# A change to a kernel

A Trainium2 kernel in raw Bass. Each change is traced through the code before it is run; then its result is given, and at the end why.

## The inputs

From the reference program:

~~~python
D_MODEL = 2048
BATCH = 1
SEQ = 256
DEPTH = 2
CHUNK = 64
RET_WIDTH = D_MODEL // 2
RET_HEADS = 4
RET_HEAD_DIM = RET_WIDTH // RET_HEADS
ROPE_BASE = 10000.0
RET_GN_EPS = 1e-5
RWKV_WIDTH = D_MODEL - RET_WIDTH
RWKV_HEAD_DIM = 64
RWKV_HEADS = RWKV_WIDTH // RWKV_HEAD_DIM
RWKV_LN_EPS = 64e-5
DECAY_RANK = _rwkv_lora_rank(1.8, 0.5)
ICLR_RANK = _rwkv_lora_rank(1.8, 0.5)
VRES_RANK = _rwkv_lora_rank(1.3, 0.5)
GATE_RANK = _rwkv_lora_rank(0.6, 0.8)
RET_IN = 4 * RET_WIDTH
RWKV_IN = 3 * RWKV_WIDTH + DECAY_RANK + ICLR_RANK + GATE_RANK
EVEN_IN = RET_IN + RWKV_IN
LRU_WIDTH = D_MODEL
LRU_BLOCK = 256
LRU_BLOCKS = LRU_WIDTH // LRU_BLOCK
CONV_WIDTH = 4
LRU_C = 8.0
D_FF = 4 * D_MODEL
NORM_EPS = 1e-6
N_EVEN = (DEPTH + 1) // 2
N_ODD = DEPTH // 2
kernel_name = 'hybrid_retention_rwkv7_rglru_trunk'
~~~

The reference program's inputs, by name, type and shape:

~~~text
x: float32 [1, 256, 2048]
ev_norm: float32 [1, 2048]
ev_w_in: float32 [1, 2048, 7456]
ev_w_out: float32 [1, 2048, 2048]
rw_mu: float32 [1, 3360]
rw_w0: float32 [1, 1024]
rw_w2: float32 [1, 64, 1024]
rw_a0: float32 [1, 1024]
rw_a2: float32 [1, 64, 1024]
rw_g2: float32 [1, 160, 1024]
rw_k_k: float32 [1, 1024]
rw_k_a: float32 [1, 1024]
rw_r_k: float32 [1, 16, 64]
rw_lnx_w: float32 [1, 1024]
rw_lnx_b: float32 [1, 1024]
rw_v0: float32 [0, 1024]
rw_v1: float32 [0, 1024, 32]
rw_v2: float32 [0, 32, 1024]
od_norm: float32 [1, 2048]
od_w_in: float32 [1, 2048, 4096]
od_conv_w: float32 [1, 4, 2048]
od_conv_b: float32 [1, 2048]
od_gx_w: float32 [1, 8, 256, 256]
od_gx_b: float32 [1, 2048]
od_ga_w: float32 [1, 8, 256, 256]
od_ga_b: float32 [1, 2048]
od_lam: float32 [1, 2048]
od_w_out: float32 [1, 2048, 2048]
ff_norm: float32 [2, 2048]
ff_w1: float32 [2, 2048, 8192]
ff_w2: float32 [2, 8192, 2048]
final_norm: float32 [2048]
~~~

## The kernel

This version passes the check below. Parts that the changes do not touch are left out, as marked.

~~~python
from contextlib import ExitStack
import concourse.bass as bass
from concourse import mybir
ALU = mybir.AluOpType
ACT = mybir.ActivationFunctionType
AX_X = mybir.AxisListType.X
F32 = mybir.dt.float32
F32R = mybir.dt.float32r
P = 128
T = 256
HALVES = T // P
D = 2048
KT = D // P
WIDE = 512
# ... lines 15 to 21 left out
RW_BLOCKS = 8
# ... lines 23 to 35 left out
for _name, _n in (("mu", 27), ("w0", 8), ("a0", 8), ("k_k", 8), ("k_a", 8), ("r_k", 8), ("lnx_w", 8), ("lnx_b", 8),
# ... lines 37 to 40 left out
CIDENT, CONES, CLEVEL = 0, 128, 256
# ... lines 42 to 48 left out
def trunk(nc, x_in, params, consts, cossin, rdecay, ev_w_in, ev_w_out, rw_w2, rw_a2, rw_g2, od_w_in, gx_w, ga_w,
          od_w_out, ff_w1, ff_w2, final_norm, out):
    ctx = ExitStack()
    with ctx:
# ... lines 53 to 55 left out
        def sem(name):
            if name not in sems:
                sems[name] = ctx.enter_context(nc.semaphore(name))
            return sems[name]
# ... lines 60 to 66 left out
        class Region:
            def __init__(self, at):
                self.at = at
            def __call__(self, name, shape, dt=F32):
                t = nc.alloc_sbuf_tensor_at(name, shape, dt, offset=slab_start + self.at)
                self.at += nbytes(shape)
                assert self.at <= SLAB, (name, self.at)
                return t
        lasting = Region(0)
        x = lasting("x", [P, HALVES, D])
        xT_both = lasting("xT_both", [P, KT, 2, T], F32R)
        xT_hi, xT_lo = xT_both[:, :, 0, :], xT_both[:, :, 1, :]
        raw = lasting("raw", [P, RING, KU, WIDE])
        w_hi = lasting("w_hi", [P, RING, KU, WIDE], F32R)
        w_lo = lasting("w_lo", [P, RING, KU, WIDE], F32R)
        HALF = KT // 2 * T * 4
# ... lines 83 to 88 stand in the diff
        lam = lasting("lam", [P, 6, KT])
        stg = lasting("stg", [P, 2, HALVES, WIDE])
        junk = lasting("junk", [P, WIDE])
        rstd_row = lasting("rstd_row", [P, T])
        ident = con[:, CIDENT:CIDENT + P]
        at_a = Region(low)
        hidA_hi, hidA_lo = (at_a(n, [P, KT // 2, T], F32R) for n in ("hidA_hi", "hidA_lo"))
        at_b = Region(low + 4 * HALF)
        hidB_hi, hidB_lo = (at_b(n, [P, KT // 2, T], F32R) for n in ("hidB_hi", "hidB_lo"))
        early = Region(low)
        ret_tok = early("ret_tok", [P, 8, HALVES, WIDE])
        z = early("z", [P, 3 * RW_BLOCKS, T])
        rw = Region(early.at)
        lora_in = rw("lora_in", [P, 4, T])
        lora_w = rw("lora_w", [P, 3, P])
        half_bias = rw("half_bias", [P, 2, RW_BLOCKS])
        rw_matrices = rw.at
# ... lines 106 to 120 left out
        after_levels = Region(rw.at + CHUNK * NCHUNK * 4)
# ... lines 122 to 126 left out
        scaled = after_levels("scaled", [P, CHUNK])
        assert after_levels.at <= rw.at
        assert rw.at <= rw_matrices + 25088
        rw.at = rw_matrices + 25088
# ... lines 131 to 136 stand in the diff
        scores = rt("scores", [P, 2, HALVES, T])
        rstat, rmean, rdev = (rw("rstat", [P, HALVES, 6]), rw("rmean", [P, RET_HEADS, HALVES, 2]),
                              rw("rdev", [P, RET_HEADS, HALVES]))
        od_a = Region(low)
        gate_a = od_a("gate_a", [P, KT, T])
        od_b = Region(low + 4 * HALF)
        gate_x = od_b("gate_x", [P, KT, T])
        x_rest = Region(low + 2 * HALF)
# ... lines 145 to 148 left out
        acc_pair = [ctx.enter_context(nc.psum_tensor(f"acc_pair{i}", [P, 2, WIDE], F32)) for i in range(2)]
        acc = [acc_pair[i // 2][:, i % 2, :] for i in range(4)]
        tp_pair = [ctx.enter_context(nc.psum_tensor(f"tp_pair{i}", [P, 2, WIDE], F32)) for i in range(2)]
# ... lines 152 to 170 left out
        def wait_count(eng, s, value):
            if not isinstance(value, int) or value > 0:
# ... lines 173 to 177 left out
        def split_hi(act, n, j, wide=WIDE):
            act.wait_ge(raw_landed[j % RING], 16 * (2 * n + j // RING + 1))
            wait_count(act, unit_used, 8 * n + j - RING + 1)
            act.activation(w_hi[:, j % RING, :, 0:wide], raw[:, j % RING, :, 0:wide], ACT.Copy).then_inc(hi_ready, 1)
        def split_lo(dve, n, j, wide=WIDE):
            dve.wait_ge(hi_ready, 8 * n + j + 1)
            dve.tensor_tensor(w_lo[:, j % RING, :, 0:wide], raw[:, j % RING, :, 0:wide],
                              w_hi[:, j % RING, :, 0:wide], ALU.subtract).then_inc(lo_ready, 1)
        def multiply_part(pe, n, part, lhs, bank, wide=WIDE):
# ... lines 187 to 189 left out
            hi, lo = lhs(kt)
            o, tok = acc[2 * bank + h][:, 0:wide], slice(h * P, (h + 1) * P)
            wh, wl = w_hi[:, j % RING, kt % KU, 0:wide], w_lo[:, j % RING, kt % KU, 0:wide]
            nc.tensor.matmul(o, hi[:, tok], wh, start=(kt == 0), stop=False)
            nc.tensor.matmul(o, hi[:, tok], wl, start=False, stop=False)
            last = nc.tensor.matmul(o, lo[:, tok], wh, start=False, stop=(kt == KT - 1))
            if part % 4 == 3:
                last.then_inc(unit_used, 1)
        def four(bank):
            return acc[2 * bank], acc[2 * bank + 1], tp[2 * bank], tp[2 * bank + 1]
# ... lines 200 to 219 left out
        def multiply_last_half(pe, n, lhs, bank, h):
            for kt in range(KT // 2, KT):
                j = kt // KU
                pe.wait_ge(lo_ready, 8 * n + j + 1)
                hi, lo = lhs(kt)
                o, tok = acc[2 * bank + h][:, :], slice(h * P, (h + 1) * P)
                wh, wl = w_hi[:, j % RING, kt % KU, :], w_lo[:, j % RING, kt % KU, :]
                nc.tensor.matmul(o, hi[:, tok], wh, start=False, stop=False)
                nc.tensor.matmul(o, hi[:, tok], wl, start=False, stop=False)
                last = nc.tensor.matmul(o, lo[:, tok], wh, start=False, stop=(kt == KT - 1))
            last.then_inc(sem("half_done"), 1)
        def multiply_unit(pe, n, j, lhs, bank, wide=WIDE):
# ... lines 232 to 239 left out
        def pe_group(pe, g, lhs, prev=None, side=None):
            if g["free"]:
                pe.wait_ge(*g["free"])
            for j in range(UNITS):
# ... lines 244 to 251 left out
                elif g.get("halves") and j >= UNITS // 2:
                    if j == UNITS - 1:
                        for h in range(HALVES):
# ... lines 255 to 335 left out
        def act_squares(act, g, col):
            for h in range(HALVES):
# ... lines 338 to 341 left out
                wait_count(act, ssq_done, HALVES * g["xs"] + h)
# ... lines 343 to 347 left out
        def dve_variance_of_x(dve, g):
            dve.wait_ge(ssq_done, HALVES * (g["xs"] + 1))
# ... lines 350 to 352 left out
        def act_after_transpose(act, g):
            b = g["bank"]
            if g["post"] == "x" and g.get("summed", True):
                if not g.get("loaded"):
                    act_squares(act, g, g["col"])
                if g["transposed"]:
                    act.wait_ge(t_done[b], g["tused"] + 1)
                    for c in range(4):
                        kt = g["col"] // P + c
                        act.activation(xT_hi[:, kt, :], tp[2 * b + c // 2][:, (c % 2) * T:(c % 2 + 1) * T], ACT.Copy,
                                       scale=pcol(g["gain"], kt)).then_inc(t_hi, 1)
# ... lines 364 to 374 left out
                    last = dve.tensor_tensor(xs, acc[2 * g["bank"] + h][:, :], xs, ALU.add)
# ... lines 376 to 382 left out
        def dve_after_transpose(dve, g):
# ... lines 384 to 394 left out
            if g["post"] == "square":
                hi, lo = (hidA_hi, hidA_lo) if g["g"] < 2 else (hidB_hi, hidB_lo)
# ... lines 397 to 403 left out
        def dve_finish_norm(dve, g, late=False):
# ... lines 405 to 407 left out
        def step(role, eng, g, w, row0, col0, lhs, prev, side=None):
# ... lines 409 to 437 left out
        def mlp_group(c, q, g, gain):
# ... lines 439 to 443 left out
            k, last = g - 4, isinstance(q, int) and q == QUARTERS - 1
            at = dict(n=n + 4, tused=c["tused"], xu=c["xu"] + 4 * q, xs=c["xs"], thi=c["thi"], lhs=c["lhs"], norm=c["norm"])
            r = residual(at, k, gain, last=last)
            r["free"] = (sum_ready, 2 * (idx + g - 1)) if k < 2 else (x_updated, at["xu"] + k - 1)
# ... lines 448 to 450 left out
        def row_side(c):
            def side(role, eng, j):
                if role == "dve" and j == 7:
                    eng.wait_ge(rstd_ready, c["norm"])
                    for h in range(HALVES):
                        eng.tensor_scalar(rstd_diag[:, h, :], ident, rstd[:, h:h + 1], None, ALU.mult).then_inc(diag_ready, 1)
                elif role == "pe" and j == 6:
                    eng.wait_ge(x_updated, c["xu"])
                    eng.wait_ge(diag_ready, 2 * c["layer"] + 2)
                    for h in range(HALVES):
                        last = nc.tensor.matmul(acc[2][:, h * P:(h + 1) * P], con[:, CALL:CALL + P], rstd_diag[:, h, :],
# ... lines 462 to 464 left out
        def row_copy(c):
            def side(role, eng, j):
                if role == "act" and j == 1:
                    eng.wait_ge(row_done, c["layer"] + 1)
                    eng.activation(rstd_row[:, :], acc[2][:, 0:T], ACT.Copy).then_inc(row_ready, 1)
# ... lines 470 to 503 left out
        out_t, cen_t, csq_t, sq_t, kk_t, b_t, km_t, nrm_t = (tile(stg, i) for i in range(8))
        rho_t, em_t = junk[:, 0:T], junk[:, T:2 * T]
# ... lines 506 to 515 left out
        def rkv(i, odd):
# ... lines 517 to 519 left out
            return dict(n=1 + v, bank=1 - odd, post="z", wide=WIDE, need=None, stg=1 + v, norm=1, move=move,
                        free=None if isinstance(v, int) and v == 0 else (stg_written, 2 * v), tused=2 + odd + i,
# ... lines 522 to 524 left out
        def once(eng, name, count):
            eng.wait_ge(sem(name), count)
        class Own:
            def __init__(self, eng, name, it=0, per=0, done=0):
                self.eng, self.sem, self.base, self.per, self.k = eng, sem(name), it * per + done, per, 0
# ... lines 530 to 536 left out
        R_BLOCK, K_BLOCK, V_BLOCK = 0, RW_BLOCKS, 2 * RW_BLOCKS
        def chunks(t):
            return t.rearrange("p (c t) -> p c t", c=NCHUNK)
        def by_chunk(t):
            return t.rearrange("p (b a n) -> p b a n", b=2, a=2)
        def in_chunks(t):
            return t.rearrange("p (c n) -> p c n", c=NCHUNK)
        def over_chunks(col, wide=P):
            return con[:, col:col + wide].rearrange("p (o n) -> p o n", o=1).broadcast_to((P, NCHUNK, wide))
        def pcol_at(name, p):
            return par[:, bass.ds(p + COLS[name][0], 1)]
        def z_at(p, block):
            return z[:, bass.ds(p + block, 1), :].rearrange("p o t -> p (o t)")
        def mix_difference(dve, own, dst, src, rows=P):
            dve.tensor_tensor(dst[0:rows, 1:T], src[0:rows, 0:T - 1], src[0:rows, 1:T], ALU.subtract).then_inc(own, 1)
# ... lines 552 to 565 left out
        def rwkv_prepare_dve(dve):
            for i, name in enumerate(("w0", "a0")):
                c0 = COLS[name][0]
                dve.tensor_scalar(half_bias[:, i, :], par[:, c0:c0 + RW_BLOCKS], 0.5, None, ALU.mult)\
# ... lines 570 to 574 left out
            for i, (dst, dif, n) in enumerate(zip((out_t, cen_t, csq_t), (rho_t, em_t, bon_t), rows)):
                once(dve, "lora_difference", 2 * i + 2)
                mu = par[0:n, COLS["mu"][0] + 24 + i:COLS["mu"][0] + 25 + i]
                dve.scalar_tensor_tensor(dst[0:n], dif[0:n], mu, z_lora[0:n, i, :], ALU.mult, ALU.add)\
                   .then_inc(sem("lora_mixed"), 1)
        def rwkv_prepare_act(act):
            once(act, "rw_zeroed", 7)
            once(act, "lora_mixed", 3)
            done = sem("lora_inputs")
            act.activation(lora_in[0:64, 0, :], out_t[0:64], ACT.Tanh).then_inc(done, 1)
            act.activation(lora_in[64:128, 1, :], out_t[64:128], ACT.Copy).then_inc(done, 1)
            act.activation(lora_in[:, 2, :], cen_t, ACT.Sigmoid).then_inc(done, 1)
            act.activation(lora_in[0:32, 3, :], csq_t[0:32], ACT.Sigmoid).then_inc(done, 1)
            once(act, "half_bias_ready", 2)
        def dve_front_mix(dve, q, early=False):
            if early:
                temps = tuple(level_a[:, 3 + i, :, :, :].rearrange("p b h n -> p (b h n)") for i in range(3))
            else:
                temps = kk_t, b_t, km_t
                if not isinstance(q, int):
                    dve.wait_ge(sem("kappa_ready"), 4 * q)
                    dve.wait_ge(sem("bonus_in"), q)
            dif = sem("difference")
            for t, block in zip(temps, (K_BLOCK, R_BLOCK, V_BLOCK)):
                mix_difference(dve, dif, t, z_at(q, block))
            for i, (t, block) in enumerate(zip(temps, (K_BLOCK, R_BLOCK, V_BLOCK))):
                dve.wait_ge(dif, 6 * q + 2 * i + 2)
                dve.scalar_tensor_tensor(z_at(q, block), t, pcol_at("mu", q + block), z_at(q, block), ALU.mult, ALU.add)\
                   .then_inc(sem("mixed"), 1)
        def dve_front_decay(dve, own, q):
            dve.wait_ge(sem("tanh_ready"), 2 * q + 1)
            own(dve.tensor_scalar(thw_t, thw_t, 1.0, None, ALU.add))
            dve.tensor_tensor_scan(sum_t, con[:, CSEG:CSEG + T], thw_t, 0.0, ALU.mult, ALU.add)\
# ... lines 608 to 610 left out
        def dve_front_key(dve, own, q):
            dve.wait_ge(sem("mixed"), 3 * q + 3)
            own(dve.tensor_scalar(km_t, iclr_t, -1.0, pcol_at("k_a", q), ALU.add, ALU.mult))
            own(dve.scalar_tensor_tensor(km_t, km_t, 1.0, z_at(q, K_BLOCK), ALU.add, ALU.mult))
        def dve_front_sum(dve, q, bank=acc[0]):
            dve.wait_ge(sem("kk_sum_done"), q + 1)
# ... lines 617 to 623 left out
        def dve_front_beta(dve, own, q):
            own(dve.scalar_tensor_tensor(kk_t, z_at(q, K_BLOCK), pcol_at("k_k", q), nrm_t, ALU.mult, ALU.mult))
            own(dve.tensor_tensor(b_t, kk_t, iclr_t, ALU.mult))
            own.end()
        def dve_front_keys(dve, q):
            dve.wait_ge(sem("decay_ready"), 2 * q + 2)
            dve.tensor_tensor(beta_in[:, :, :], chunks(b_t), chunks(em_t), ALU.mult).then_inc(sem("kappa_ready"), 1)
            dve.tensor_tensor(key_in[:, :, :], chunks(km_t), chunks(em_t), ALU.mult).then_inc(sem("kappa_ready"), 1)
        def dve_front_bonus(dve, q):
            dve.scalar_tensor_tensor(sq_t, z_at(q, R_BLOCK), pcol_at("r_k", q), km_t, ALU.mult, ALU.mult)\
               .then_inc(sem("bonus_in"), 1)
        def dve_front_kappa(dve, q):
            dve.tensor_tensor(kappa_in, by_chunk(kk_t), decay[:, :, 0:CHUNK].rearrange('p (b a) n -> p b a n', a=2), ALU.mult).then_inc(sem("kappa_ready"), 1)
        def dve_front_rho(dve, q):
            dve.tensor_tensor(rho_in, by_chunk(z_at(q, R_BLOCK)), decay[:, :, 1:CHUNK + 1].rearrange('p (b a) n -> p b a n', a=2), ALU.mult)\
               .then_inc(sem("kappa_ready"), 1)
# ... lines 640 to 645 stand in the diff
                           bias=half_bias[:, 0, bass.ds(q, 1)]).then_inc(sem("tanh_ready"), 1)
            act.activation(iclr_t, rate, ACT.Tanh, scale=0.5,
                           bias=half_bias[:, 1, bass.ds(q, 1)]).then_inc(sem("tanh_ready"), 1)
        def act_front_exp(act, q):
            act.wait_ge(sem("log_decay_ready"), q + 1)
            act.activation(decay[:, :, 1:CHUNK + 1], chunks(sum_t), ACT.Exp, scale=-DECAY_C / 2).then_inc(sem("decay_ready"), 1)
            act.activation(em_t, sum_t, ACT.Exp, scale=DECAY_C / 2).then_inc(sem("decay_ready"), 1)
# ... lines 653 to 655 left out
        def act_front_v(act, q):
            act.activation(v_in[:, :, :], chunks(z_at(q, V_BLOCK)), ACT.Copy).then_inc(sem("v_ready"), 1)
        def mm(out, lhsT, rhs, first=True, last=True):
            return nc.tensor.matmul(out, lhsT, rhs, start=first, stop=last)
        def mm_heads(out, lhsT, rhs, first=True, last=True):
            for h in (slice(0, CHUNK), slice(CHUNK, P)):
                done = mm(out[h], lhsT[h], rhs[h], first, last)
            return done
        ones = con[:, CONES:CONES + P]
        eye = con[:, CEYE:CEYE + CHUNK]
        centre = con[:, CCENTRE:CCENTRE + P]
# ... lines 667 to 675 left out
        def over_items(col, wide):
            return con[:, col:col + wide].rearrange("p (a b n) -> p a b n", a=1, b=1).broadcast_to((P, 2, 2, wide))
# ... lines 678 to 687 left out
        state_banks = (acc[1][:, 0:CHUNK], acc[0][:, T:T + CHUNK], acc[1][:, 0:CHUNK])
        out_banks = tuple(tp[1 - c % 2][:, (c // 2) * CHUNK:(c // 2 + 1) * CHUNK] for c in range(NCHUNK))
        out_turned = tp_pair[0][:, ::-1, 0:P].rearrange("p a (b n) -> p b a n", b=2)
# ... lines 691 to 694 left out
        def pe_front_lora_heads(pe, q):
            pe.wait_ge(sem("front_lora_landed"), 32 * (q + 1))
            pe.wait_ge(sem("tanh_ready"), 2 * q)
            for m in (slice(0, CHUNK), slice(CHUNK, P)):
                mm(acc[1][m, 0:T], lora_w[0:CHUNK, 0, m], lora_in[0:CHUNK, 0, :])
                last = mm(tp[3][m, 0:T], lora_w[CHUNK:P, 0, m], lora_in[CHUNK:P, 1, :])
            last.then_inc(sem("lora_done"), 1)
        def pe_front_lora(pe, q, bank=acc[1]):
            pe.wait_ge(sem("front_lora_landed"), 32 * (q + 1))
            if not isinstance(q, int) or q:
                pe.wait_ge(sem("tanh_ready"), 2 * q)
            mm(bank[:, 0:T], lora_w[:, 0, :], lora_in[:, 0, :])
            mm(bank[:, T:2 * T], lora_w[:, 0, :], lora_in[:, 1, :]).then_inc(sem("lora_done"), 1)
# ... lines 708 to 727 stand in the diff
            dve.tensor_scalar(csq_t, bank[:, 0:T], 1.0 / CHUNK, RW_EPS, ALU.mult, ALU.add).then_inc(sem("variance_ready"), 1)
        def act_deviation(act, n):
            act.wait_ge(sem("variance_ready"), n + 1)
            act.activation(csq_t, csq_t, ACT.Sqrt).then_inc(sem("deviation_ready"), 1)
        def dve_inverse_deviation(dve, own, n):
            dve.wait_ge(sem("deviation_ready"), n + 1)
            own(dve.reciprocal(csq_t, csq_t))
        def dve_affine(dve, own, n):
            dve.wait_ge(sem("out_copied"), n + 1)
            own(dve.tensor_tensor(cen_t, cen_t, csq_t, ALU.mult))
            own(dve.tensor_scalar(cen_t, cen_t, pcol_at("lnx_w", n), pcol_at("lnx_b", n), ALU.mult, ALU.add))
# ... lines 739 to 741 left out
        def dve_gate(dve, own, n, bank=acc[0]):
            dve.tensor_tensor(cen_t, cen_t, bank[:, T:2 * T], ALU.mult).then_inc(sem("gated"), 1)
            own.end()
        def act_result_hi(act, n):
            act.wait_ge(sem("gated"), n + 1)
            act.activation(hidB_hi[:, bass.ds(n, 1), :].rearrange("p o t -> p (o t)"), cen_t, ACT.Copy).then_inc(sem("rw_hi"), 1)
        def dve_result_lo(dve, n):
            dve.wait_ge(sem("rw_hi"), n + 1)
            dve.tensor_tensor(hidB_lo[:, bass.ds(n, 1), :].rearrange("p o t -> p (o t)"), cen_t,
                              hidB_hi[:, bass.ds(n, 1), :].rearrange("p o t -> p (o t)"), ALU.subtract)\
               .then_inc(sem("rw_split"), 1)
            dve.wait_ge(sem("rw_split"), n + 1)
        def rwkv_pool(pool, p, gate, front, turns=None):
# ... lines 755 to 764 left out
            if front:
                pool.wait_ge(sem("lora_done"), p + 2)
                load_front_lora(pool, p + 2)
        def rwkv_dve(dve, p, norm, front):
            g, q = RET_N + p, p + 1
            own = Own(dve, "dve_own", p, 4)
            front_own = Own(dve, "front_own", q, 7)
            norm_own = Own(dve, "norm_own", p - 1, 4)
            if front and norm:
# ... lines 774 to 779 stand in the diff
            own(dve.tensor_tensor(level_a[:, 0, :, :, :], kappa_products, over_items(CFIRST, CHUNK), ALU.mult))
            dve.tensor_tensor(inv[:, :, :, :], level_a[:, 0, :, :, :], over_items(CEYE, CHUNK), ALU.add)\
               .then_inc(sem("inv_start"), 1)
            dve.wait_ge(sem("products_done"), 2 * p + 2)
            dve.tensor_tensor(by_beta[:, :, :, 0:2, :].rearrange("p b h k n -> p b h (k n)"), beta_products,
# ... lines 785 to 790 left out
            for l in range(1, LEVELS):
                dve.wait_ge(sem("y_done"), 5 * p + l)
                dve.tensor_tensor(w_inv[:, :, :, :], over_items(CEYE, CHUNK), levels_turned, ALU.subtract).then_inc(sem("w_ready"), 1)
                dve.wait_ge(sem("inv_t_done"), 5 * p + l)
                dve.tensor_copy(inv_t[:, :, :, :], inverse_turned)\
                   .then_inc(sem("inv_t_ready"), 1)
                if l == 1 and norm:
                    dve_inverse_deviation(dve, norm_own, p - 1)
                if l == 2:
# ... lines 800 to 809 stand in the diff
                    dve_front_key(dve, front_own, q)
            if front:
                dve_front_sum(dve, q)
            split_lo(dve, g, 5)
            dve.wait_ge(sem("bonus_done"), p + 1)
            dve.tensor_tensor(bon_t, acc[0][:, 0:T], z_at(p, V_BLOCK), ALU.mult).then_inc(sem("bonus_ready"), 1)
# ... lines 816 to 834 left out
            if front:
# ... lines 836 to 839 left out
            if front:
# ... lines 841 to 850 left out
        def rwkv_act(act, p, norm, front):
            g, q = RET_N + p, p + 1
            act.wait_ge(sem("tokens_done"), 2 * p + 1)
            act.activation(v_tok[:, :, :, :], from_turned(tp[0][:, 0:T]), ACT.Copy).then_inc(sem("tokens_ready"), 1)
            act.activation(kappa_tok[:, :, :, :], from_turned(tp[0][:, T:2 * T]), ACT.Copy).then_inc(sem("tokens_ready"), 1)
            act.wait_ge(sem("tokens_done"), 2 * p + 2)
# ... lines 857 to 862 stand in the diff
            if norm:
                act_deviation(act, p - 1)
            for l in range(1, LEVELS):
                act.wait_ge(sem("inv_done"), 5 * p + l)
                act.activation(inv[:, :, :, :], levels, ACT.Copy).then_inc(sem("inv_ready"), 1)
                if l == 1:
                    split_hi(act, g, 4)
# ... lines 870 to 875 stand in the diff
                if l == 3:
                    if norm:
                        act_result_hi(act, p - 1)
                    split_hi(act, g, 6)
                if l == 4:
                    if front:
                        act_front_exp(act, q)
            act.wait_ge(sem("kappa_solved"), p + 1)
            act.activation(kappa_neg[:, :, :, :], kappa_solved, ACT.Copy, scale=-1.0).then_inc(sem("kappa_neg_ready"), 1)
            split_hi(act, g, 7)
            if front:
# ... lines 887 to 893 stand in the diff
                act.activation(ret_tok[:, bass.ds(p, 1), h, :].rearrange("p o n -> p (o n)"), acc[2 + h][:, :], ACT.Copy,
                               scale=rstd[:, h:h + 1]).then_inc(stg_written, 1)
        def more(pe, p, parts, m):
            due = min(32, parts[0] + m)
# ... lines 898 to 900 left out
        def rwkv_pe(pe, p, norm, front, parts):
# ... lines 902 to 905 left out
            for h, b, a in items():
                c = 2 * b + a
                last = mm(kappa_products[half(a), b, h, :], kappa_in[half(h), b, a, :], beta_in[half(h), c, :])
            last.then_inc(sem("products_done"), 1)
            for h, b, a in items():
                c = 2 * b + a
                last = mm(beta_products[half(a), b, h, :].rearrange("p (k n) -> p k n", k=2), beta_in[half(h), c, :], seen[half(h), b, :, a, :])
            for h, b, a in items():
                c = 2 * b + a
                last = mm(key_products[half(a), b, h, :].rearrange("p (k n) -> p k n", k=2), key_in[half(h), c, :], seen[half(h), b, :, a, :])
# ... lines 916 to 921 left out
            for b in range(2):
                mm(tp[0][:, b * P:(b + 1) * P], pair_of_chunks(v_in, b).rearrange("p a n -> p (a n)"), centre)
            for b in range(2):
                last = nc.tensor.transpose(tp[0][:, T + b * P:T + (b + 1) * P], seen[:, b, 0, :, :].rearrange("p a n -> p (a n)"), ident)
            last.then_inc(sem("tokens_done"), 1)
            for i, t in enumerate((key_in, beta_in)):
                for b in range(2):
                    last = nc.tensor.transpose(tp[1][:, i * T + b * P:i * T + (b + 1) * P],
                                               pair_of_chunks(t, b).rearrange("p a n -> p (a n)"), ident)
# ... lines 931 to 935 left out
            for h, b, a in items():
                last = mm(rhs_first[half(a), b, h, :], seen_v[half(a), b, h, :], v_tok[half(a), b, h, :])
# ... lines 938 to 941 left out
            if front:
                pe_front_lora_heads(pe, p + 1)
            pe.wait_ge(sem("rhs_ready"), p + 1)
            for l in range(1, LEVELS):
# ... lines 946 to 948 left out
                for h, b, a in items():
                    last = mm(levels_turned[half(h), a, b, :], level_a[half(a), l, b, h, :], inv[half(a), b, h, :])
                last.then_inc(sem("y_done"), 1)
                for b in range(2):
                    last = nc.tensor.transpose(tp[2][:, b * P:(b + 1) * P], inv[:, b, :, :].rearrange("p h n -> p (h n)"), ident)
                last.then_inc(sem("inv_t_done"), 1)
                more(pe, p, parts, 2)
                if l == 4 and front:
# ... lines 957 to 959 left out
                for h, b, a in items():
                    to, w, x = levels[half(a), b, h, :], w_inv[half(h), a, b, :], inv_t[half(h), a, b, :]
                    last = mm(to, x, w) if l < LEVELS - 1 else mm(to, w, x)
                last.then_inc(sem("inv_done"), 1)
                if l < LEVELS - 1:
                    more(pe, p, parts, 1)
            if front:
# ... lines 967 to 973 stand in the diff
            last.then_inc(sem("kappa_solved"), 1)
            for h, b, a in items():
                last = mm(rhs_solved[half(a), b, h, :], inv[half(a), b, h, :], rhs_tok[half(a), b, h, :])
            last.then_inc(sem("rhs_solved"), 1)
            def add_items(out, c, left, right, first, last):
                for h in range(2):
                    done = mm(out[half(h)], left[half(c % 2), c // 2, h, :], right[half(c % 2), c // 2, h, :], first, last)
                return done
            if front:
# ... lines 983 to 985 left out
            for b, h, a in ((0, 0, 1), (0, 1, 1), (1, 0, 0), (1, 0, 1), (1, 1, 0), (1, 1, 1)):
                last = mm(mixed_products[half(h), a, b, :, :].rearrange("p k n -> p (k n)"), kappa_neg[half(a), b, h, :],
# ... lines 988 to 993 left out
            def step_state(c):
                return mm_heads(state_banks[c], step_t[:, c - 1, :], state[:, c - 1, :], first=False)
# ... lines 996 to 998 left out
            def out_state(c):
                return mm_heads(out_banks[c], state[:, c - 1, :], rho_mixed[:, c - 1, :], first=False)
# ... lines 1001 to 1022 left out
        def first_front(role, eng, j):
            if role == "dve":
# ... lines 1025 to 1030 left out
                if j == 7:
# ... lines 1032 to 1034 left out
                    dve_front_sum(eng, 0, acc[2])
# ... lines 1036 to 1039 left out
            elif role == "act":
# ... lines 1041 to 1045 left out
                if j == 7:
                    split_hi(eng, RET_N, 0)
                    split_hi(eng, RET_N, 1)
                    act_front_tanh(eng, 0, acc[3], acc[3][:, T:2 * T])
                    act_front_exp(eng, 0)
                    act_front_root(eng, 0)
            elif role == "pe":
                if j == 6:
                    once(eng, "masks_landed", 16)
                    once(eng, "lora_inputs", 4)
                    eng.wait_ge(stg_written, 12)
                    pe_front_sum(eng, 0, acc[2])
                    pe_front_lora(eng, 0, acc[3])
        def even_in(role, eng, prev, parts):
            def first_norm(role, eng, j):
                if role == "act":
                    if j in (1, 2, 3, 6):
# ... lines 1063 to 1066 left out
                elif role == "dve" and j == 7:
                    dve_variance_of_x(eng, prev)
                    dve_finish_norm(eng, prev, late=True)
            step(role, eng, LORA, ev_w_in, 0, RET_IN + 3 * RET_W, xT, prev, first_norm)
            if role == "sp":
                eng.dma_start(con[:, P:], consts[:, P:]).then_inc(sem("masks_landed"), 16)
# ... lines 1073 to 1088 left out
        def rwkv(role, eng, parts):
            LAST = RW_BLOCKS - 1
            if role == "sp":
                with eng.Fori(0, RW_BLOCKS) as p:
                    for j in range(UNITS):
                        load_unit(eng, RET_N + p, j, ev_w_in, 0, p * WIDE)
            elif role == "pool":
# ... lines 1096 to 1105 left out
                for p in range(4, RW_BLOCKS):
# ... lines 1107 to 1129 left out
        rot_a, rot_b = (z[:, V_BLOCK + i, :].rearrange("p (h n) -> p h n", h=HALVES) for i in (2, 3))
# ... lines 1131 to 1134 left out
        def rotate_step(pool, item, i):
# ... lines 1136 to 1147 left out
            out, a, b, op = ((rot_a, t1, ret_sin, ALU.mult), (rot_b, t2, ret_sin, ALU.mult), (t1, t1, ret_cos, ALU.mult),
                             (t2, t2, ret_cos, ALU.mult), (t1, t1, rot_b, ALU.subtract), (t2, t2, rot_a, ALU.add))[i]
            pool.tensor_tensor(out, a, b, op).then_inc(products if i < 4 else rotated, 1)
        RET_DONE = 2 * (RET_STG + 8)
        LAST = RW_BLOCKS - 1
        QK_BANKS = ((2, 3), (0, 1), (2, 3), (0, 1))
        OUT_BANKS = (tp[2], tp[3], tp[0], tp[1])
        SCORE_BANKS = (acc[3], acc[2], acc[3], acc[2])
        Y_BANKS = (acc[2], acc[3], tp[2], tp[3])
        def y_ret(h, half=None):
            return qT[:, 2 * h:2 * h + 2, :] if half is None else qT[:, 2 * h + half, :]
        def retention(role, eng, g, w):
# ... lines 1160 to 1162 left out
            elif role == "pool":
                once(eng, "out_done", RW_BLOCKS)
# ... lines 1165 to 1171 left out
            elif role == "dve":
                def mask(h):
# ... lines 1174 to 1177 left out
                    for m in range(HALVES):
# ... lines 1179 to 1181 left out
                def stats(h):
                    once(eng, "ret_out_done", h + 1)
                    for i in range(HALVES):
                        eng.bn_stats(rstat[:, i, :], OUT_BANKS[h][:, i * T:(i + 1) * T]).then_inc(sem("ret_stats"), 1)
                    once(eng, "ret_stats", 4 * h + 2)
                    for i in range(HALVES):
# ... lines 1188 to 1192 left out
                def norm(a):
# ... lines 1194 to 1196 left out
                    if a == 1:
                        for h in (2, 3):
                            for i in range(HALVES):
# ... lines 1200 to 1205 left out
                    for h in (2 * a, 2 * a + 1):
                        for i in range(HALVES):
                            eng.tensor_scalar(y_ret(h, i), OUT_BANKS[h][:, i * T:(i + 1) * T], rmean[:, h, i, 0:1],
                                              rdev[:, h, i:i + 1], ALU.subtract, ALU.mult).then_inc(sem("ret_normed"), 1)
# ... lines 1210 to 1229 left out
                for h in range(RET_HEADS):
# ... lines 1231 to 1233 left out
                    eng.tensor_tensor(hidA_lo[:, 2 * h:2 * h + 2, :], Y_BANKS[h][:, :].rearrange("p (c t) -> p c t", c=2),
                                      hidA_hi[:, 2 * h:2 * h + 2, :], ALU.subtract).then_inc(sem("ret_split"), 1)
                split_lo(eng, n, 6)
                split_lo(eng, n, 7)
            elif role == "act":
# ... lines 1239 to 1263 left out
                for h in (2, 3):
                    for i in range(HALVES):
                        gate = ret_view(3, h, half=i)
                        eng.activation(gate, gate, ACT.Copy, scale=rdev[:, h, i:i + 1]).then_inc(sem("gate_scaled"), 1)
                for h in range(RET_HEADS):
                    once(eng, "y_turned", h + 1)
                    eng.activation(hidA_hi[:, 2 * h:2 * h + 2, :], Y_BANKS[h][:, :].rearrange("p (c t) -> p c t", c=2),
                                   ACT.Copy).then_inc(sem("ret_hi"), 1)
# ... lines 1272 to 1356 left out
        def out_projection(role, eng, c, w, gain, free, tp_first, need, prev=None, side=None):
# ... lines 1358 to 1396 left out
        def lambda_exp(act):
            once(act, "lambda_own", 2)
            act.activation(lam_e, lam_a, ACT.Exp, scale=-1.0).then_inc(sem("lambda_exp"), 1)
# ... lines 1400 to 1453 left out
        def odd_product(role, eng, k):
# ... lines 1455 to 1460 left out
            elif role == "act":
                once(eng, *(("root_in", k + 3) if k < 2 else ("scanned", k + 1)))
                once(eng, *(("odd_mixed", k + 1) if k < 2 else ("odd_mixed_late", k - 1)))
                eng.activation(a[0][:, c:c + 4, :], quad(gate_t, k), ACT.Copy).then_inc(sem("odd_hi"), 1)
# ... lines 1465 to 1477 left out
        def odd_decays(act, k):
            once(act, "lambda_ready", 1)
            once(act, "bx_ready", k + 1)
            for t, func, name in ((conv, ACT.Exp, "decays_ready"), (gate_t, ACT.Tanh, "tangents_ready")):
                for kt in range(4 * k, 4 * k + 4):
                    act.activation(t[:, kt, :], gate_a[:, kt, :], func, scale=lam[:, 5, kt:kt + 1]).then_inc(sem(name), 1)
        def odd_roots(act, k):
            once(act, "root_in", k + 1)
            act.activation(quad(gate_t, k), quad(gate_t, k), ACT.Sqrt, scale=-1.0).then_inc(sem("roots_ready"), 1)
# ... lines 1487 to 1513 left out
        def odd_side(v):
            def side(role, eng, j):
                if role == "dve":
                    if v == 1 and j == 3:
                        lambda_start(eng, Own(eng, "lambda_own"))
                    if v == 1 and j == 6:
                        lambda_end(eng, Own(eng, "lambda_own", done=3))
# ... lines 1521 to 1585 left out
        def keep_busy(n):
            for i in range(n):
                nc.tensor.matmul(acc[3][:, 0:P], ident, ident, start=True, stop=True)
# ... lines 1589 to 1603 left out
        def _(sp):
            sp.dma_start(ident, consts[:, CIDENT:CIDENT + P]).then_inc(tables_landed, 16)
# ... lines 1606 to 1615 left out
            for h in range(HALVES):
# ... lines 1617 to 1620 left out
            sp.wait_ge(out_stored, 16 * 4 * HALVES)
        @block.gpsimd
        def _(pool):
            program("pool", pool)
            pool.wait_ge(gain_landed, 16)
            for k in range(3):
                pool.wait_ge(ssq_done, HALVES * (C_END["xs"] - 3 + k))
                xs = x[:, :, k * WIDE:(k + 1) * WIDE]
                gains = gain_row[:, k * WIDE:(k + 1) * WIDE].rearrange("p (o n) -> p o n", o=1).broadcast_to((P, HALVES, WIDE))
                pool.tensor_tensor(xs, xs, gains, ALU.mult).then_inc(gained, 1)
# ... lines 1631 to 1637 stand in the diff
            for h in range(HALVES):
                act.wait_ge(last_updated, h + 1)
                act.wait_ge(ssq_done, HALVES * last["xs"] + h)
                act.activation(junk[:, :], x[:, h, 3 * WIDE:D], ACT.Square, accum_out=ssq[:, 3, h:h + 1]).then_inc(ssq_done, 1)
# ... lines 1642 to 1644 left out
                for k in range(2):
                    xs = x[:, h, k * WIDE:(k + 1) * WIDE]
                    act.activation(xs, xs, ACT.Copy, scale=rstd[:, h:h + 1]).then_inc(out_ready[k], 1)
        @block.vector
        def _(dve):
# ... lines 1650 to 1653 left out
            for h in range(HALVES):
                xs = x[:, h, 3 * WIDE:D]
                dve.wait_ge(sem("half_done"), h + 1)
                dve.tensor_tensor(xs, acc[2 * last["bank"] + h][:, :], xs, ALU.add).then_inc(last_updated, 1)
                dve.wait_ge(ssq_done, HALVES * last["xs"] + h + 1)
# ... lines 1659 to 1675 left out
def const_table():
# ... lines 1677 to 1685 left out
    cols += [strict, inclusive, np.ones((P, CHUNK)), inclusive, col == row]
    cols.append(np.broadcast_to(np.arange(T)[None, :] % CHUNK != 0, (P, T)))
    cols.append(np.ones((P, P)))
# ... lines 1689 to 1702 left out
def kernel(**inputs):
# ... lines 1704 to 1711 left out
    table = dict(mu=a["rw_mu"], w0=a["rw_w0"], a0=a["rw_a0"], k_k=a["rw_k_k"], k_a=a["rw_k_a"], r_k=a["rw_r_k"],
# ... lines 1713 to 1730 left out
~~~

## The check

Each version is built for the chip and then run in the instruction-level simulator with its race detector on. The run must end, and the outputs must be finite and agree with the reference within bounds. A version can fail by a data race, a semaphore race, a deadlock, NaN or inf, wrong values, a read of memory that it has not written, or a refusal by the build. The simulator fills memory that was never written with NaN and refuses most reads of bytes that still belong to an earlier tile.

## Change 1, to the kernel above

~~~diff
--- before.py
+++ after.py
@@ -83,6 +83,7 @@
         low, shared_end = lasting.at, lasting.at + 93568
         lasting = Region(shared_end)
         par = lasting("par", [P, NPAR])
+        con_at = lasting.at
         con = lasting("con", [P, NCONST])
         ssq = lasting("ssq", [P, 4, HALVES])
         rstd = lasting("rstd", [P, HALVES])
@@ -131,6 +132,9 @@
         decay = rw("decay", [P, NCHUNK, CHUNK + 1])
         decay_end = rw("decay_end", [P, NCHUNK])
         extra = rw("extra", [P, 4, T])
+        late = Region(low + 7 * HALVES * WIDE * 4)
+        sums_hi, sums_lo, bonus_hi, bonus_lo = (late(n, [P, T], F32R) for n in ("sums_hi", "sums_lo", "bonus_hi", "bonus_lo"))
+        ones_r = Region(con_at + CONES * 4)("ones_r", [P, P], F32R)
         rt = Region(rw_matrices)
         qT, kT = rt("qT", [P, 8, T]), rt("kT", [P, 8, T])
         table_d = rt("table_d", [P, RET_HEADS, HALVES, T])
@@ -640,6 +644,23 @@
         def act_front_square(act, q):
             act.wait_ge(sem("mixed"), 3 * q + 3)
             act.activation(b_t, z_at(q, K_BLOCK), ACT.Square, scale=pcol_at("k_k", q)).then_inc(sem("kk_square"), 1)
+        def act_front_square_hi(act, q):
+            act.activation(sums_hi[:, :], z_at(q, K_BLOCK), ACT.Square, scale=pcol_at("k_k", q)).then_inc(sem("kk_square"), 1)
+        def dve_front_square_lo(dve, q):
+            dve.wait_ge(sem("kk_square"), 2 * q + 1)
+            dve.tensor_tensor(sums_lo[:, :], b_t, sums_hi[:, :], ALU.subtract).then_inc(sem("sums_low"), 1)
+        def act_bonus_hi(act, p):
+            act.wait_ge(sem("bonus_in"), p + 1)
+            act.activation(bonus_hi[:, :], sq_t, ACT.Copy).then_inc(sem("bonus_hi_ready"), 1)
+        def dve_bonus_lo(dve, p):
+            dve.wait_ge(sem("bonus_hi_ready"), p + 1)
+            dve.tensor_tensor(bonus_lo[:, :], sq_t, bonus_hi[:, :], ALU.subtract).then_inc(sem("bonus_lo_ready"), 1)
+        def dve_square_lo(dve, n):
+            dve.wait_ge(sem("centred_square"), 2 * n + 2)
+            dve.tensor_tensor(sums_lo[:, :], csq_t, sums_hi[:, :], ALU.subtract).then_inc(sem("sums_low"), 1)
+        def mm_ones(out, hi, lo):
+            mm(out, ones_r[:, :], hi[:, :], last=False)
+            return mm(out, ones_r[:, :], lo[:, :], first=False)
         def act_front_tanh(act, q, bank=acc[1], rate=tp[3][:, 0:T]):
             act.wait_ge(sem("lora_done"), q + 1)
             act.activation(thw_t, bank[:, 0:T], ACT.Tanh, scale=0.5,
@@ -708,20 +729,30 @@
         def pe_front_sum(pe, q, bank=acc[0]):
             if not isinstance(q, int) or q > 1:
                 pe.wait_ge(sem("gated"), q - 1)
-            pe.wait_ge(sem("kk_square"), q + 1)
-            mm(bank[:, 0:T], ones, b_t).then_inc(sem("kk_sum_done"), 1)
+            if not isinstance(q, int) or q:
+                pe.wait_ge(sem("sums_low"), 2 * q - 1)
+                mm_ones(bank[:, 0:T], sums_hi, sums_lo).then_inc(sem("kk_sum_done"), 1)
+            else:
+                pe.wait_ge(sem("kk_square"), q + 1)
+                mm(bank[:, 0:T], ones, b_t).then_inc(sem("kk_sum_done"), 1)
         def pe_variance(pe, n, bank=acc[0]):
             pe.wait_ge(sem("bonus_ready"), n + 1)
             pe.wait_ge(sem("gate_lora_landed"), 32 * (n + 1))
-            pe.wait_ge(sem("centred_square"), n + 1)
-            mm(bank[:, 0:T], ones, csq_t)
+            if n != RW_BLOCKS - 1:
+                pe.wait_ge(sem("sums_low"), 2 * n + 2)
+                mm_ones(bank[:, 0:T], sums_hi, sums_lo)
+            else:
+                pe.wait_ge(sem("centred_square"), 2 * n + 1)
+                mm(bank[:, 0:T], ones, csq_t)
             mm(bank[:, T:2 * T], lora_w[:, 1, :], lora_in[:, 2, :], last=False)
             mm(bank[:, T:2 * T], lora_w[:, 2, :], lora_in[:, 3, :], first=False).then_inc(sem("variance_done"), 1)
-        def act_out(act, n):
+        def act_out(act, n, last):
             act.wait_ge(sem("out_done"), n + 1)
             if not isinstance(n, int) or n:
                 act.wait_ge(sem("rw_split"), n)
             act.activation(by_chunk(csq_t), out_turned, ACT.Square).then_inc(sem("centred_square"), 1)
+            if not last:
+                act.activation(by_chunk(sums_hi[:, :]), out_turned, ACT.Square).then_inc(sem("centred_square"), 1)
             act.activation(by_chunk(cen_t), out_turned, ACT.Copy).then_inc(sem("out_copied"), 1)
         def dve_variance(dve, n, bank=acc[0]):
             dve.wait_ge(sem("variance_done"), n + 1)
@@ -774,6 +805,7 @@
                 dve_front_mix(dve, q)
             if norm:
                 split_lo(dve, g, 1)
+                dve_square_lo(dve, p - 1)
                 dve.wait_ge(sem("state_ready"), 3 * p)
             own(dve.tensor_copy(decay_end[:, :], decay[:, :, CHUNK]))
             dve.wait_ge(sem("products_done"), 2 * p + 1)
@@ -800,10 +832,13 @@
                     split_lo(dve, g, 3)
                     if norm:
                         dve_affine(dve, norm_own, p - 1)
+                    dve_bonus_lo(dve, p)
                 if l == 3:
                     if norm:
                         dve_add_bonus(dve, norm_own, p - 1)
                         dve_gate(dve, norm_own, p - 1)
+                    if front:
+                        dve_front_square_lo(dve, q)
                     split_lo(dve, g, 4)
                 if l == 4 and front:
                     dve_front_decay(dve, front_own, q)
@@ -857,6 +892,7 @@
             act.activation(key_tok[:, :, :, :], from_turned(tp[1][:, 0:T]), ACT.Copy).then_inc(sem("tokens_ready"), 1)
             act.activation(beta_tok, from_turned(tp[1][:, T:2 * T]), ACT.Copy).then_inc(sem("tokens_ready"), 1)
             split_hi(act, g, 2)
+            act_bonus_hi(act, p)
             act.wait_ge(sem("rhs_done"), p + 1)
             act.activation(rhs_tok[:, :, :, :], rhs_first, ACT.Copy).then_inc(sem("rhs_ready"), 1)
             split_hi(act, g, 3)
@@ -870,6 +906,7 @@
                     if front:
                         act.wait_ge(sem("kappa_ready"), 4 * q)
                         act_front_square(act, q)
+                        act_front_square_hi(act, q)
                         act_front_tanh(act, q)
                 if l == 2:
                     split_hi(act, g, 5)
@@ -887,7 +924,7 @@
                 act_front_root(act, q)
                 act_front_v(act, q)
             split_hi(act, g + 1, 0)
-            act_out(act, p)
+            act_out(act, p, not front)
             split_hi(act, g + 1, 1)
             act.wait_ge(unit_used, 8 * (g + 1))
             for h in range(HALVES):
@@ -967,7 +1004,8 @@
                 pe.wait_ge(sem("kk_sum_read"), p + 2)
             else:
                 pe.wait_ge(sem("gated"), p)
-            mm(acc[0][:, 0:T], ones, sq_t).then_inc(sem("bonus_done"), 1)
+            pe.wait_ge(sem("bonus_lo_ready"), p + 1)
+            mm_ones(acc[0][:, 0:T], bonus_hi, bonus_lo).then_inc(sem("bonus_done"), 1)
             pe.wait_ge(sem("inv_ready"), 5 * p + 5)
             for h, b, a in items():
                 last = mm(kappa_solved[half(a), b, h, :], inv[half(a), b, h, :], kappa_tok[half(a), b, h, :])
@@ -1631,7 +1669,7 @@
         @block.scalar
         def _(act):
             act.wait_ge(tables_landed, 16)
-            act.activation(junk[:, 0:1], ident[:, 0:1], ACT.Copy).then_inc(sem("act_begun"), 1)
+            act.activation(junk[:, 0:1], ident[:, 0:1], ACT.Copy)
             act.wait_ge(par_landed, 16)
             last = program("act", act)
             act.wait_ge(gained, 2)
~~~

### Trace

1. The diff, in order.
- `con_at` records the byte where `con` begins.
- `late` places `sums_hi, sums_lo, bonus_hi, bonus_lo` (F32R, [128,256]) at `low + 7*HALVES*WIDE*4`. `ones_r` is an F32R name over `con` at `CONES*4`.
- New helpers split squares and bonus into hi and lo. `mm_ones` is a two-matmul group.
- `pe_front_sum`, `pe_variance` and the bonus matmul use the pairs, except q=0 and n=7. The semaphores are `kk_square`, `centred_square`, `sums_low`, `bonus_hi_ready`, `bonus_lo_ready`.
- `act_out` gains `last`, plus a second Square into `sums_hi`.
- `rwkv_dve` gains `dve_square_lo`, `dve_bonus_lo`, `dve_front_square_lo`. `rwkv_act` gains `act_bonus_hi`, `act_front_square_hi`.
- The first ACT instruction loses its `act_begun` increment.

2. Addresses. One `ret_tok` block is 2*512*4 = 4096 bytes, so block 7 is low+28672 to low+32768. Four tiles of 1024 bytes fill exactly that. `hidA` ends at low+16384. `hidB_hi` and `z` begin at low+32768. No slab growth arises. The bytes belong to `ret_tok[:, 7]`, which ACT writes at p=7. The contents of `x_rest` and some other uses of block 7 are left out.

3. Does the p=7 write of `ret_tok` destroy a live value? The last bonus matmul (p=7) reads `bonus_hi/lo`. ACT passes `act.wait_ge(sem("kappa_solved"), p + 1)` before that write, and the matmuls behind `kappa_solved` follow the bonus on PE, whose matmuls complete in program order. Variance 6 read `sums`, and `act_deviation(6)` waited for `variance_ready`. Variance 7 takes `csq_t`, and `act_out(7, True)` skips `sums_hi`. Block 7 is dead by then.

4. q=0 gives 1 through the first front, whose ACT line for it is left out. Each later q gives 2, so the total after q is 2q+1: q=1 gives 3, q=4 gives 9, q=7 gives 15. `dve_front_square_lo` waits for `2 * q + 1`, which covers both ACT writes. PE at q=0 waits for 1.

5. `sums_low` counts. DVE at p=0 issues only the square of q=1: value 1, and PE waits `2*1-1 = 1`. At p=1, `dve_square_lo(0)` gives 2 and variance 0 waits 2. The square of q=2 gives 3 and PE waits 3. At p=4, variance 3 waits 8 and q=5 waits 9. At p=7, `dve_square_lo(6)` gives 14 and variance 6 waits 14. All increments come from one engine, so the values agree.

6. `centred_square`: two per n for n=0..6, making 14, then one for n=7, making 15. `dve_square_lo(n)` waits 2n+2, hence both Squares. Variance 7 waits `2*7+1 = 15`. That matches.

7. Can `sums_hi` be overwritten early? At step p, `act_front_square_hi(p+1)` follows `act_deviation(p-1)`, which waits for `variance_ready`. DVE gives that after `variance_done`, so PE has finished both matmuls. `dve_square_lo` also finished, since PE needed `sums_low`. Then `act_out(p)` rewrites `sums_hi` after `out_done` p+1. The placement of `pe_front_sum` on PE is left out, but `dve_front_sum` waits for `kk_sum_done` before DVE feeds the later work, and the output needs that work. The reads are ordered.

8. `sums_lo`: `dve_square_lo(p-1)` comes after the previous step's `dve.wait_ge(sem("kk_sum_done"), q + 1)`. `dve_front_square_lo` at l=3 comes after `dve_inverse_deviation`, which rests on `variance_done`. Each PE reader is finished.

9. `csq_t` and `b_t` have a new DVE reader. DVE later writes `csq_t` in `dve_variance` after `variance_done`, which rests on `sums_low`. `b_t` is rewritten in `dve_front_beta` after the sum. The next ACT writes are guarded by `rw_split` and `kappa_ready`. No unguarded overwrite shows.

10. Bonus pair. `act_bonus_hi(p)` waits for `bonus_in` p+1. The front of the previous step supplies it, as the wait `bonus_in >= q` in `dve_front_mix` at the start of step p also requires. The old `bonus_hi` reader on PE precedes `kappa_solved` p, which ACT already awaited. DVE rewrites `bonus_lo` after `dve.wait_ge(sem("bonus_done"), p + 1)` of the former step. `sq_t` is rewritten by DVE, which has already waited for `bonus_hi_ready`.

11. Could the new waits form a cycle? `dve_square_lo(p-1)` needs `act_out(p-1)`. The preceding `split_lo(dve, g, 1)` already needs `split_hi(act, g + 1, 1)` of the former step, issued after `act_out`. So this wait adds no new dependence on ACT. `dve_bonus_lo` at l=2 needs ACT before its `rhs_done` wait, while DVE has passed l=1. `dve_front_square_lo` at l=3 needs ACT's l=1 block, whose inputs exist by then. PE's sum sits beyond l=3 if it is in the left-out `l == 4 and front` lines; `dve_front_sum` after the loop fits that.

12. PSUM. `mm_ones` issues start=True, then start=False on the same 256 columns of `acc[0]`, with nothing between on PE. The first clears the bits of the bank and the second adds. The old single matmul cleared the same bank at the same place. The variance's second half begins with its own start, after the first group is complete.

13. `pe_variance` tests `n != RW_BLOCKS - 1` without an `isinstance` guard. For a Python int it is exact. For a loop value the comparison must come out true; an ordinary object does so. How the library's values answer is not printed, and whether PE runs a dynamic loop is left out.

14. `ones_r`. Its bytes are filled by `eng.dma_start(con[:, P:], consts[:, P:])` under the name `con`, as F32; no instruction writes under `ones_r`. `pe_front_sum` at q=0 already follows `masks_landed`, so by address they are written before the first read. A value of 1.0 is exact in any rounding. Whether the builder demands an F32R producer under that name is not something the Trainium skill says. Both operands of each matmul are F32R, as in `multiply_part`.

15. Accuracy. The hi tile is a rounded F32R value, the lo tile is the fp32 remainder, and the ones are exact. Both sums accumulate in fp32 PSUM, so the error is near that of the fp32 product. ACT's recomputed Square has the same input and scale as the fp32 copy, so the remainder is small.

16. `act_begun`. No printed line waits for it, though parts are left out. The write to `junk[:, 0:1]` stays. Later `junk` uses start with ACT Squares that signal `ssq_done`. Three new semaphores come and one goes; the total cannot be formed.

17. Weighing. Counts, reuse of block 7 and both matmul pairs close as far as the printed lines go. The riskiest access is `ones_r`, an F32R read of bytes a DMA wrote as F32; `masks_landed` orders it. A build refusal there is the leading remaining danger, with the unguarded `!=` behind it. The forecast is that the version should pass.

Verdict before the run: it passes the check (chance of passing: 69 in 100).

### Result

The version read memory that it had not written, or went out of bounds.

~~~text
RuntimeError: Attempt to read data for sbuf tensor ones_r_98 (id: 56) accessed memory that's potentially conflicting with
  - con_55 (line 71, 
~~~

## Trying a fix

The message, cut after `(line 71, `, refuses a read through `ones_r_98` of bytes that belong to `con_55`; line 71 is the allocation in `Region.__call__`. `ones_r = Region(con_at + CONES * 4)` names columns of `con`, filled by `con[:, P:]`'s DMA. `mm_ones` reads that name, but nothing writes it. Step 14's ordering by `masks_landed` supplies no owner. The F32 `ones` is still read at q=0 and n=7, so taking over those bytes would move the refusal there. A repair can use separate bytes, written as F32R before the first `mm_ones`. `rstd_row` is likely dead until the MLP's `row_copy` and adds no slab bytes. ACT can copy `ones` there, counted on `bonus_hi_ready`: DVE passes that wait before its first `sums_low` increment.

~~~diff
--- before.py
+++ after.py
@@ -84,5 +84,4 @@
         lasting = Region(shared_end)
         par = lasting("par", [P, NPAR])
-        con_at = lasting.at
         con = lasting("con", [P, NCONST])
         ssq = lasting("ssq", [P, 4, HALVES])
@@ -91,4 +90,5 @@
         stg = lasting("stg", [P, 2, HALVES, WIDE])
         junk = lasting("junk", [P, WIDE])
+        row_at = lasting.at
         rstd_row = lasting("rstd_row", [P, T])
         ident = con[:, CIDENT:CIDENT + P]
@@ -135,5 +135,5 @@
         late = Region(low + 7 * HALVES * WIDE * 4)
         sums_hi, sums_lo, bonus_hi, bonus_lo = (late(n, [P, T], F32R) for n in ("sums_hi", "sums_lo", "bonus_hi", "bonus_lo"))
-        ones_r = Region(con_at + CONES * 4)("ones_r", [P, P], F32R)
+        ones_r = Region(row_at)("ones_r", [P, P], F32R)
         rt = Region(rw_matrices)
         qT, kT = rt("qT", [P, 8, T]), rt("kT", [P, 8, T])
@@ -654,5 +654,5 @@
             act.activation(bonus_hi[:, :], sq_t, ACT.Copy).then_inc(sem("bonus_hi_ready"), 1)
         def dve_bonus_lo(dve, p):
-            dve.wait_ge(sem("bonus_hi_ready"), p + 1)
+            dve.wait_ge(sem("bonus_hi_ready"), p + 2)
             dve.tensor_tensor(bonus_lo[:, :], sq_t, bonus_hi[:, :], ALU.subtract).then_inc(sem("bonus_lo_ready"), 1)
         def dve_square_lo(dve, n):
@@ -1088,4 +1088,6 @@
                     act_front_exp(eng, 0)
                     act_front_root(eng, 0)
+                    once(eng, "masks_landed", 16)
+                    eng.activation(ones_r[:, :], ones, ACT.Copy).then_inc(sem("bonus_hi_ready"), 1)
             elif role == "pe":
                 if j == 6:
~~~

`ones_r` now has its own producer, and `con` keeps its bytes. The copy makes `bonus_hi_ready` one; bonus p makes it p+2, the new wait. At p=0 that wait at l=2 precedes the square remainder at l=3, so `sums_low` carries the order to PE. No slab bytes or semaphore are added. The remaining risks are a left-out use of `rstd_row` during the recurrence and a second fault behind the first; passing is more likely than not. Chance of passing: 77 in 100.

The patched version passed the check.

The run confirms that the refusal is gone and that the check accepts the shifted `bonus_hi_ready` count; the patched version was not run on a chip. The patch cures the fault: ACT really writes `ones_r`. That `rstd_row` is dead during the recurrence rests on left-out lines; the passing check found no conflict there. The ACT wait on `masks_landed` adds nothing, because `act_front_tanh` waits for `lora_done` from PE, which waited first. A fresh `lasting` tile for `ones_r`, written by the same ACT copy, should also do if `SLAB` has room; that was not run.

## Why change 1 failed

The rule, from the message and the stated check, is that bytes belong to the tensor that last wrote them, and most reads through another tensor are refused. Before the change the sums read `ones`, a view of `con` itself, so writer and reader shared one tensor.

On a chip only the checker's objection seems to remain: an SBUF operand is an address and a pattern, the DMA has filled those bytes from `consts`, and PE waits for `masks_landed` 16 first. No chip run shows it; not run.

The trace in hindsight. Step 14 met the decisive fact: "no instruction writes under `ones_r`". It then treated "by address they are written before the first read" as enough and turned to whether the builder wants an F32R producer. The stated check refuses most reads of bytes that still belong to an earlier tile, and `mm_ones` made such a read, so the absence of a write under that name was already the failure.

Step 17 repeated the error: it named a build refusal as the leading danger, let `masks_landed` settle the access and forecast a pass. That semaphore orders the bytes in time but does not change their owner. The doubt in step 13 over `n != RW_BLOCKS - 1` was no fault for this check: the patched version keeps that line and passes. The counts in steps 4 to 6 hold on recount.

To carry over. When a change overlays a new tensor on bytes of an existing one, find an instruction that writes them through the new tensor before its first read. A semaphore that orders the write made under the old name does not satisfy this simulator.
